# A change to a kernel

A Trainium2 kernel in Tile for eight cores. Each change is traced through the code before it is run; then its result is given, and at the end why.

## The inputs

From the reference program:

~~~python
D_MODEL = 1024
BATCH = 1
SEQ = 2048
DEPTH = 1
CTX_LEN = 256
GRID_W = 64
N_MIXERS = 4
BRANCH_W = D_MODEL // 2
MIX_W = N_MIXERS * BRANCH_W
HEAD_DIM = 64
N_HEADS_A = BRANCH_W // HEAD_DIM
A_CONV = 4
RG_C = 8.0
B_CONV = 3
C_CONV = 31
POOL_WINDOWS = (2, 4, 8, 16)
POOL_GROUP = BRANCH_W // len(POOL_WINDOWS)
N_IN_SLOTS = 11
IN_W = N_IN_SLOTS * BRANCH_W
RMS_EPS = 1e-6
LN_EPS = 1e-5
kernel_name = "hybrid_parallel_group_flow_backbone"
_drawn_inputs = setup_float32
def setup_float32(seed: int = 0) -> dict:
    key = jax.random.key(0)
    ks = jax.random.split(key, 26)
    f32 = jnp.float32
    nrm = lambda k, shape, s: jax.random.normal(k, shape, f32) * s
    u = jax.random.uniform(ks[12], (DEPTH, 2, BRANCH_W), f32, minval=0.9, maxval=0.999)
    pa = u ** (1.0 / RG_C)
    a_lam = jnp.log(pa) - jnp.log1p(-pa)
    return {
        "x": nrm(ks[0], (BATCH, SEQ, D_MODEL), 1.0),
        "c": nrm(ks[1], (BATCH, D_MODEL), 1.0),
        "ctx": nrm(ks[2], (BATCH, CTX_LEN, D_MODEL), 1.0),
        "c_ctx": nrm(ks[3], (D_MODEL,), 1.0),
        "mod_w": nrm(ks[4], (DEPTH, D_MODEL, 3 * D_MODEL), 0.5 * D_MODEL ** -0.5),
        "mod_b": nrm(ks[5], (DEPTH, 3 * D_MODEL), 0.02),
        "norm_g": 1.0 + nrm(ks[6], (DEPTH, D_MODEL), 0.05),
        "w_in": nrm(ks[7], (DEPTH, D_MODEL, IN_W), D_MODEL ** -0.5),
        "w_out": nrm(ks[8], (DEPTH, MIX_W, D_MODEL), MIX_W ** -0.5),
        "a_conv": nrm(ks[9], (DEPTH, 2, A_CONV, BRANCH_W), A_CONV ** -0.5),
        "a_wr": nrm(ks[10], (DEPTH, 2, N_HEADS_A, HEAD_DIM, HEAD_DIM), HEAD_DIM ** -0.5),
        "a_br": nrm(ks[11], (DEPTH, 2, BRANCH_W), 0.1),
        "a_wi": nrm(ks[13], (DEPTH, 2, N_HEADS_A, HEAD_DIM, HEAD_DIM), HEAD_DIM ** -0.5),
        "a_bi": nrm(ks[14], (DEPTH, 2, BRANCH_W), 0.1),
        "a_lam": a_lam,
        "b_conv": nrm(ks[15], (DEPTH, B_CONV, BRANCH_W), B_CONV ** -0.5),
        "c_conv": nrm(ks[16], (DEPTH, C_CONV, BRANCH_W), C_CONV ** -0.5),
        "c_ln_g": 1.0 + nrm(ks[17], (DEPTH, BRANCH_W), 0.05),
        "c_ln_b": nrm(ks[18], (DEPTH, BRANCH_W), 0.02),
        "c_pw": nrm(ks[19], (DEPTH, BRANCH_W, BRANCH_W), BRANCH_W ** -0.5),
        "c_pw_b": nrm(ks[20], (DEPTH, BRANCH_W), 0.02),
        "d_w": nrm(ks[21], (DEPTH, len(POOL_WINDOWS), POOL_GROUP, POOL_GROUP), POOL_GROUP ** -0.5),
        "d_b": nrm(ks[22], (DEPTH, len(POOL_WINDOWS), POOL_GROUP), 0.02),
        "d_scale": 1.0 + nrm(ks[23], (DEPTH, BRANCH_W), 0.1),
        "final_g": 1.0 + nrm(ks[24], (D_MODEL,), 0.05),
    }
def setup_float32(seed=0):
    import zlib
    import numpy as np
    out = dict(_drawn_inputs(seed))
    spreads = {}
    factors = {'ctx': 200.0,
     'a_br': 8.0,
     'a_bi': 5.6,
     'c_ln_g': 22.802,
     'c_ln_b': 55.519,
     'c_pw_b': 41.663,
     'd_b': 8.0,
     'd_scale': 6.321,
     'c_ctx': 2.73}
    for name, (base, spread) in spreads.items():
        noise = np.random.default_rng([zlib.crc32(name.encode()), seed]).standard_normal(out[name].shape)
        drawn = base * np.exp(spread * noise) if base else spread * noise
        out[name] = __import__('jax').numpy.asarray(drawn.astype(out[name].dtype))
    for name, factor in factors.items():
        out[name] = (out[name] * factor).astype(out[name].dtype)
    return out
def setup_inputs():
    return {k: jnp.asarray(v).astype(jnp.bfloat16) for k, v in setup_float32(0).items()}
~~~

## The kernel

This version passes the check below. Parts that the changes do not touch are left out, as marked.

~~~python
import numpy as np
from concourse import mybir
import concourse.bass as bass
from concourse.libnrt import PhysicalAddress, get_dma_mask_from_physical, logical_to_physical_core_id
F32 = mybir.dt.float32
BF = mybir.dt.bfloat16
AF = mybir.ActivationFunctionType
ALU = mybir.AluOpType
ET = mybir.EngineType
GRP = [list(range(8))]
ALL8 = ("core_a", "core_b", "hbm")
W = 512
VA, ZA, BB, BC, BV, ZB, CA, CG, ZC, DV, ZD = range(11)
NP = 4
def input_shard_spec():
    return {
        "x": (None, ALL8, None),
        "ctx": (None, ALL8, None),
        "mod_w": (None, None, ALL8),
        "mod_b": (None, ALL8),
        "a_conv": (None, None, None, ALL8),
        "a_wr": (None, None, ALL8, None, None),
        "a_wi": (None, None, ALL8, None, None),
        "a_br": (None, None, ALL8),
        "a_bi": (None, None, ALL8),
        "a_lam": (None, None, ALL8),
        "b_conv": (None, None, ALL8),
        "c_conv": (None, None, ALL8),
    }
def _pool_inv_counts():
    m = np.zeros((4, 32, 64), np.float32)
    for g, w in enumerate((2, 4, 8, 16)):
        def cnt(n):
            i = np.arange(n)
            return np.clip(i + w // 2, 0, n) - np.clip(i - w // 2, 0, n)
        m[g] = 1.0 / (np.outer(cnt(32), cnt(64)) * 4.0 ** (3 - g))
    return m.reshape(4, 2048)
def kernel(tc, ins, outs):
    nc = tc.nc
    inv_dram = nc.inline_tensor(_pool_inv_counts(), name="pool_inv")
    pid = nc.partition_id()
    with (
        tc.sbuf_pool(name="main", bufs=1) as P,
        tc.sbuf_pool(name="rot", bufs=2) as R2,
        tc.psum_pool(name="ps", bufs=1) as PS,
    ):
        with tc.manual_schedule(engines={ET.PE, ET.Activation, ET.DVE, ET.Pool, ET.SP}):
            _body(tc, nc, ins, outs[0][0], inv_dram, pid, P, R2, PS)
def _body(tc, nc, ins, out, inv_dram, pid, P, R2, PS):
    V, S, G_, T_, SP = nc.vector, nc.scalar, nc.gpsimd, nc.tensor, nc.sync
    def ip(name, shape=(128, 512)):
        return PS.tile(list(shape), F32, name=name, tag="ip", bufs=4)
    def cvp(name, shape=(128, 512)):
        return PS.tile(list(shape), F32, name=name, tag="cv", bufs=4)
    mod_all = P.tile([128, 8, 3, 2], F32, name="mod_all")
    hAB = P.tile([128, 8 * 8 * 288], BF, name="hAB")
    hX = [hAB[:, 4096 * p:4096 * p + 4096].rearrange("p (a r k c) -> p a r k c", a=2, r=8, k=8) for p in range(NP)]
    hXc = hAB[:, 16384:18432].rearrange("p (r k c) -> p r k c", r=8, k=8)
    fin = hAB[:, 0:16384].rearrange("p (r u d) -> p r u d", r=8, u=4)
    x1r = P.tile([128, 8, 256], BF, name="x1r")
    x2r = P.tile([128, 8, 256], BF, name="x2r")
    x3r = P.tile([128, 8, 128], BF, name="x3r")
    xo = P.tile([128, 2, 1024], BF, name="xo")
    xin = ins["x"][0].rearrange("(t p) d -> p t d", p=128)
    SP.dma_start(out=xo[:, 0], in_=xin[:, 0])
    cv = P.tile([128, 2, 8], BF, name="cv")
    S.dma_start(out=cv[:, 0], in_=ins["c"][0].rearrange("(p k) -> p k", k=8))
    S.dma_start(out=cv[:, 1], in_=ins["c_ctx"][:].rearrange("(p k) -> p k", k=8))
    S.preload_act_table_set("silu_and_others")
    rowsA = P.tile([16, 128], BF, name="rowsA")
    V.memset(rowsA[:], 0.0)
    mw = P.tile([128, 8, 384], BF, name="mw", tag="t8")
    SP.dma_start(out=mw[:], in_=ins["mod_w"][0].rearrange("(p k) n -> p k n", k=8))
    SP.dma_start(out=rowsA[8:11, :], in_=ins["mod_b"][0].rearrange("(r c) -> r c", c=128))
    SP.dma_start(out=rowsA[0:8, :], in_=ins["norm_g"][0].rearrange("(r c) -> r c", c=128))
    SP.dma_start(out=rowsA[11:12, :].rearrange("o (d c) -> o d c", d=2), in_=ins["a_lam"][:])
    idf = P.tile([128, 128], F32, name="idf")
    G_.memset(idf[:], 0.0)
    G_.affine_select(out=idf[:], in_=idf[:], compare_op=ALU.not_equal, fill=1.0,
                     base=0, pattern=[[-1, 128]], channel_multiplier=1)
    rows = P.tile([64, 128], BF, name="rows")
    V.memset(rows[:], 0.0)
    rows2 = P.tile([32, 128], BF, name="rows2")
    V.memset(rows2[:], 0.0)
    ident = P.tile([128, 128], BF, name="ident")
    cst = P.tile([128, 2], F32, name="cst")
    V.memset(cst[:, 0:1], -0.5)
    V.memset(cst[:, 1:2], 1024e-6)
    ident32 = P.tile([128, 128], BF, name="ident32")
    ss = P.tile([128, 6], F32, name="ss")
    V.memset(ss[:], 0.0)
    NX, CO, XO = 2320, 4, 268
    V2 = P.tile([128, NX], BF, name="V2", tag="V2")
    V.memset(V2[:, 0:XO], 0.0)
    V.memset(V2[:, XO + 2047:NX], 0.0)
    V.tensor_copy(ident[:], idf[:])
    V.tensor_scalar_mul(ident32[:], idf[:], 32.0)
    wr = P.tile([128, 2, 128], BF, name="wr")
    V.memset(wr[:], 0.0)
    Gd = P.tile([128, 48, 32], BF, name="Gd")
    U = P.tile([64, 2080], BF, name="U", tag="U")
    G_.memset(Gd[:], 0.0)
    G_.memset(U[:, 0:16], 0.0)
    G_.memset(U[:, 2062:2080], 0.0)
    win = ins["w_in"][0].rearrange("(k p) (s c) -> p k s c", p=128, s=11)
    def load_w(name, slots, q):
        t = P.tile([128, 8, len(slots), 64], BF, name=name, tag=name)
        for i, sl in enumerate(slots):
            q.dma_start(out=t[:, :, i], in_=win[:, :, sl, bass.ds(pid * 64, 64)])
        return t
    wDA = P.tile([128, 8, 4, 64], BF, name="wDA")
    def load_da(i):
        sl = (DV, ZD, ZA, VA)[i]
        SP.dma_start(out=wDA[:, :, i], in_=win[:, :, sl, bass.ds(pid * 64, 64)])
    load_da(0)
    load_da(1)
    SP.dma_start(out=xo[:, 1], in_=xin[:, 1])
    coll = tc.collective(replica_groups=GRP, shared_outs=[t[:] for t in (mod_all, hAB, x1r, x2r, x3r)], sems=18)
    with coll as cc:
        s_mod, s_h0, s_h0b, s_h1, s_h2, s_h3, s_hc, s_x1, s_x2, s_x3, *s_fs = cc.sems
        s_f = [s_fs[0:2], s_fs[2:4], s_fs[4:6], s_fs[6:8]]
        s_ha, s_h = [s_h0, s_h0b], [None, s_h1, s_h2, s_h3]
        junkt = P.tile([128, 2, 1024], BF, name="junkt", tag="x1s")
        rstd = P.tile([128, 4], F32, name="rstd")
        dg = P.tile([128, 3, 128], BF, name="dg")
        hT = P.tile([128, NP * 2, 8, 32], BF, name="hT", tag="hT")
        hC = P.tile([128, 8, 32], BF, name="hC", tag="hC")
        sc = P.tile([128, 8, 2], BF, name="sc")
        def sumsq(t):
            S.activation(junkt[:, t, 0:512], xo[:, t, 0:512], AF.Square, accum_out=ss[:, 2 * t:2 * t + 1])
            V.scalar_tensor_tensor(out=junkt[:, t, 512:1024], in0=xo[:, t, 512:1024], scalar=1.0, in1=xo[:, t, 512:1024],
                                   op0=ALU.mult, op1=ALU.mult, accum_out=ss[:, 2 * t + 1:2 * t + 2])
        def rs(t, n=128):
            V.tensor_scalar(out=ss[0:n, 2 * t + 1:2 * t + 2], in0=ss[0:n, 2 * t + 1:2 * t + 2],
                            scalar1=ss[0:n, 2 * t:2 * t + 1], scalar2=1024e-6, op0=ALU.add, op1=ALU.add)
            G_.tensor_tensor(out=rstd[0:n, t:t + 1], in0=ss[0:n, 2 * t + 1:2 * t + 2], in1=cst[0:n, 0:1], op=ALU.pow)
            V.tensor_scalar_mul(dg[0:n, t], ident32[0:n], rstd[0:n, t:t + 1])
        def transp(t):
            tps = []
            for h in range(2):
                tp = ip("tp", (128, 4, 128))
                tps.append(tp)
                for kk in range(4):
                    k = 4 * h + kk
                    T_.matmul(tp[:, kk], lhsT=xo[:, t, k * 128:(k + 1) * 128], rhs=dg[:, t], start=True, stop=True)
            for q0, q1 in ((0, 1), (1, 4)):
                for h in range(2):
                    (S.copy if h else V.tensor_copy)(
                        hT[:, 4 * t + q0:4 * t + q1, 4 * h:4 * h + 4].rearrange("p q k j -> p k q j"),
                        tps[h][:].rearrange("p k (q j) -> p k q j", j=32)[:, :, q0:q1])
        sumsq(0)
        S.activation(sc[:].rearrange("p k v -> p v k"), cv[:], AF.Silu)
        rs(0)
        transp(0)
        hold0 = P.tile([1, 2], BF, name="hold0")
        SP.dma_start(out=hold0[:], in_=hT[0:1, 0, 7, 30:32])
        load_da(2)
        load_da(3)
        cx = P.tile([32, 1024], BF, name="cx", tag="cx")
        SP.dma_start(out=cx[:], in_=ins["ctx"][0])
        pcp = cvp("pcp")
        T_.matmul(pcp[:, 0:16], lhsT=rowsA[:], rhs=ident[0:16, 0:16], start=True, stop=True)
        mps = cvp("mps")
        for m in range(3):
            for k in range(8):
                T_.matmul(mps[:, 2 * m:2 * m + 2], lhsT=mw[:, k, m * 128:(m + 1) * 128],
                          rhs=sc[:, k], start=k == 0, stop=k == 7)
        pcA = P.tile([128, 16], F32, name="pcA")
        V.tensor_copy(pcA[:], pcp[:, 0:16])
        mod = P.tile([128, 3, 2], F32, name="mod")
        V.tensor_tensor(out=mod[:], in0=mps[:, 0:6].rearrange("p (m v) -> p m v", v=2),
                        in1=pcA[:, 8:11].unsqueeze(2).to_broadcast([128, 3, 2]), op=ALU.add)
        cc.remote_dma_broadcast_einops(mod_all[:].rearrange("p r m v -> p r (m v)"),
                                       mod[:].rearrange("p m v -> p (m v)"),
                                       remote_sem=s_mod, repeat="R p c -> S p R c")
        cc.remote_dma_broadcast_einops(hX[0][:, 0], hT[:, 0], remote_sem=s_ha[0], repeat="R p k c -> S p R k c")
        cc.remote_dma_broadcast_einops(hX[0][:, 1], hT[:, 1], remote_sem=s_ha[1], repeat="R p k c -> S p R k c")
        sumsq(1)
        rs(1)
        transp(1)
        for p in range(1, NP):
            cc.remote_dma_broadcast_einops(hX[p], hT[:, 2 * p:2 * p + 2], remote_sem=s_h[p], repeat="R p a k c -> S p a R k c")
        cc.wait_inc(s_mod, 16, acquire=[mod_all[:]])
        mq = mod_all[:].rearrange("p r m v -> p (r m) v")
        shift = mq[:, 0:8]
        gate = mq[:, 16:24, 0]
        gs = P.tile([128, 8, 2], F32, name="gs")
        V.scalar_tensor_tensor(out=gs[:], in0=mq[:, 8:16], scalar=1.0,
                               in1=pcA[:, 0:8].unsqueeze(2).to_broadcast([128, 8, 2]), op0=ALU.add, op1=ALU.mult)
        bias = P.tile([128, 5, 2], F32, name="bias")
        wva = P.tile([128, 8, 64], BF, name="wva", tag="wva")
        def fold_bias(w, i0, n):
            bp = cvp("bp")
            for i in range(n):
                for k in range(8):
                    T_.matmul(bp[:, 2 * i:2 * i + 2], lhsT=w[:, k, 2 * i:2 * i + 2].rearrange("p s c -> p (s c)"),
                              rhs=shb[:, k], start=k == 0, stop=k == 7)
            V.tensor_copy(bias[:, i0:i0 + n].rearrange("p i v -> p (i v)"), bp[:, 0:2 * n])
        def fold_scale(w):
            for k in range(8):
                V.tensor_scalar_mul(w[:, k], w[:, k], gs[:, k, 0:1])
        wDAs = P.tile([128, 8, 4, 64], BF, name="wDAs", tag="Pb")
        for i in range(2):
            for k in range(8):
                V.tensor_scalar_mul(wDAs[:, k, 2 * i:2 * i + 2], wDA[:, k, 2 * i:2 * i + 2], gs[:, k, 0:1])
            if i == 0:
                shb = P.tile([128, 8, 2], BF, name="shb")
                V.tensor_copy(shb[:], shift)
        bD, bA, bC, bB1, bB2 = [bias[:, i, 0:1] for i in range(5)]
        def rows_in(dst, src):
            SP.dma_start(out=dst, in_=src)
        rows_in(rows[20:21, :].rearrange("o (d c) -> o d c", d=2), ins["a_br"][:])
        rows_in(rows[21:22, :].rearrange("o (d c) -> o d c", d=2), ins["a_bi"][:])
        for d in range(2):
            acv = ins["a_conv"][0, d].rearrange("(q e) c -> q e c", e=2)
            rows_in(rows[26 + 2 * d:28 + 2 * d, 64:128], acv[:, 0])
            rows_in(rows[26 + 2 * d:28 + 2 * d, 0:64], acv[:, 1])
        for d in range(2):
            rows_in(wr[64 * d:64 * d + 64, 0, 64 * d:64 * d + 64], ins["a_wr"][0, d, 0])
            rows_in(wr[64 * d:64 * d + 64, 1, 64 * d:64 * d + 64], ins["a_wi"][0, d, 0])
        wC = load_w("wC", (CA, CG), SP)
        cc4 = ins["c_conv"][0, 0:28].rearrange("(m s) c -> m s c", s=4)
        for g in range(2):
            rows_in(rows[30 + 8 * g:37 + 8 * g, :].rearrange("m (s c) -> m s c", s=4),
                    cc4[:, :, g * 32:(g + 1) * 32])
            rows_in(rows[37 + 8 * g:38 + 8 * g, 0:96].rearrange("m (s c) -> m s c", s=3),
                    ins["c_conv"][0:1, 28:31, g * 32:(g + 1) * 32])
        hold = P.tile([1, 2], BF, name="hold")
        SP.dma_start(out=hold[:], in_=hT[0:1, 7, 7, 30:32])
        wzc = P.tile([128, 8, 512], BF, name="wzc", tag="wo2")
        SP.dma_start(out=wzc[:], in_=ins["w_in"][0, :, ZC * W:(ZC + 1) * W].rearrange("(k p) c -> p k c", p=128))
        rows_in(rows2[0:4, :], ins["c_ln_g"][0].rearrange("(r c) -> r c", c=128))
        rows_in(rows2[4:8, :], ins["c_ln_b"][0].rearrange("(r c) -> r c", c=128))
        rows_in(rows2[8:12, :], ins["c_pw_b"][0].rearrange("(r c) -> r c", c=128))
        rows_in(rows2[12:16, :], ins["d_b"][0])
        rows_in(rows2[16:20, :], ins["d_scale"][0].rearrange("(r c) -> r c", c=128))
        rows_in(rows2[20:23, 0:64], ins["b_conv"][0])
        wB = load_w("wB", (BC, BV, ZB, BB), SP)
        inv = P.tile([128, 1024], F32, name="inv")
        for e in range(2):
            SP.dma_start(out=inv[64 * e:64 * e + 64],
                         in_=inv_dram[bass.ds(pid // 2, 1), 1024 * e:1024 * e + 1024].to_broadcast([64, 1024]))
        cpw = P.tile([128, 4, 512], BF, name="cpw")
        SP.dma_start(out=cpw[:], in_=ins["c_pw"][0].rearrange("(k p) e -> p k e", p=128))
        dw = P.tile([128, 4, 128], BF, name="dw")
        SP.dma_start(out=dw[:], in_=ins["d_w"][0].rearrange("g p e -> p g e"))
        fg = P.tile([128, 1024], BF, name="fg")
        SP.dma_start(out=fg[:], in_=ins["final_g"][:].unsqueeze(0).to_broadcast([128, 1024]))
        def seq(ap, p):
            return ap.rearrange("p (r q j) -> p r q j", q=4, j=64)[:, :, p]
        def proj(wt, i, p, a=None):
            ps = ip("ipj", (128, 8, 64))
            x = hX[p].rearrange("p a r k c -> p r k a c")
            for k in range(8):
                lw = wt[:, k, 2 * i:2 * i + 2].rearrange("p s c -> p (s c)")
                if a is None:
                    T_.matmul(ps[:].rearrange("p r (a c) -> p r a c", a=2), lhsT=lw, rhs=x[:, :, k],
                              start=k == 0, stop=k == 7)
                else:
                    T_.matmul(ps[:, :, 32 * a:32 * a + 32], lhsT=lw, rhs=x[:, :, k, a], start=k == 0, stop=k == 7)
            return ps
        V12 = P.tile([128, 2, 48, 32], F32, name="V12", tag="V12")
        dvb = P.tile([128, 16, 64], BF, name="dvb")
        x2s = P.tile([128, 8, 256], BF, name="x2s")
        x2f = x2s[:].rearrange("p s j -> p (s j)")
        sza = P.tile([64, 2048], BF, name="sza", tag="sza")
        def D_piece(p, a=None):
            ps = proj(wDAs, 0, p, a)
            if p == 0 and a == 0:
                fold_bias(wDA, 0, 2)
            c = slice(0, 64) if a is None else slice(32 * a, 32 * a + 32)
            for e in range(2) if a is None else (a,):
                o = Gd[64 * e:64 * e + 64, 8:40].rearrange("p (r q) c -> p r q c", q=4)[:, :, p]
                S.copy(o, ps[0:64, :, 32 * e:32 * e + 32])
            S.activation(seq(x2f[64:128], p)[:, :, c], ps[64:128, :, c], AF.Silu, bias=bD[64:128])
        def A_piece(p, a=None):
            ps = proj(wDAs, 1, p, a)
            c = slice(0, 64) if a is None else slice(32 * a, 32 * a + 32)
            S.activation(seq(sza[:], p)[:, :, c], ps[0:64, :, c], AF.Silu, bias=bA[0:64])
            V.tensor_scalar_add(seq(V2[64:128, XO:XO + 2048], p)[:, :, c], ps[64:128, :, c], bA[64:128])
            V.tensor_scalar_add(seq(V2[0:64, XO - 1:XO + 2047], p)[:, :, c], ps[64:128, :, c], bA[64:128])
        ones = P.tile([128, 128], BF, name="ones")
        V.memset(ones[:], 1.0)
        avg = P.tile([128, 128], BF, name="avg")
        V.memset(avg[:], 1.0 / 512)
        i64 = P.tile([128, 64], BF, name="i64")
        V.tensor_add(i64[:], idf[:, 0:64], idf[:, 64:128])
        i32 = P.tile([128, 32], BF, name="i32")
        V.tensor_add(i32[:], i64[:, 0:32], i64[:, 32:64])
        LNG, LNB, PWB, DB, DS, BCV = 64, 68, 72, 76, 80, 84
        BR, BI, ACV, CCV = 20, 21, 26, 30
        pc = P.tile([128, 96], F32, name="pc")
        hbr = P.tile([128, 2], F32, name="hbr")
        cA = P.tile([128, 4, 64], BF, name="cA")
        cC = P.tile([128, 16, 32], BF, name="cC")
        dgg = P.tile([128, 8, 128], BF, name="dgg", tag="uT")
        gbc = P.tile([128, 1024], BF, name="gbc")
        def gate_row():
            for hh in range(2):
                gp = cvp("gp")
                for k in range(4):
                    T_.matmul(gp[:, k * 128:(k + 1) * 128], lhsT=ones[:], rhs=dgg[:, hh * 4 + k], start=True, stop=True)
                S.copy(gbc[:, hh * 512:hh * 512 + 512], gp[:])
        def consts():
            pcq = cvp("pcq")
            T_.matmul(pcq[:, 0:64], lhsT=rows[:], rhs=ident[0:64, 0:64], start=True, stop=True)
            V.tensor_copy(pc[:, 0:64], pcq[:, 0:64])
            V.tensor_scalar_mul(hbr[:], pc[:, BR:BR + 2], 0.5)
            for j in range(4):
                V.tensor_scalar(out=cA[:, j], in0=i64[:], scalar1=pc[:, ACV + j:ACV + 1 + j], scalar2=0.5,
                                op0=ALU.mult, op1=ALU.mult)
        def consts_c():
            hcw = P.tile([128, 16], F32, name="hcw")
            V.tensor_scalar_mul(hcw[:], pc[:, CCV:CCV + 16], 0.5)
            V.tensor_tensor(out=cC[:], in0=i32[:].unsqueeze(1).to_broadcast([128, 16, 32]),
                            in1=hcw[:].unsqueeze(2).to_broadcast([128, 16, 32]), op=ALU.mult)
        H12 = P.tile([128, 2, 16, 80], F32, name="H12", tag="H12")
        ha_, hb_ = H12[:, 0], H12[:, 1]
        for p in range(NP):
            if p == 0:
                for a in range(2):
                    cc.wait_inc(s_ha[a], 16, acquire=[hX[0][:, a]])
                    D_piece(0, a)
                    A_piece(0, a)
            else:
                cc.wait_inc(s_h[p], 16, acquire=[hX[p]])
                D_piece(p)
                A_piece(p)
            if p == 0:
                S.activation(junkt[0:32, 0], cx[:], AF.Square, accum_out=ss[0:32, 4:5])
                rs(2, 32)
                tpc = cvp("tpc", (128, 8, 32))
                for k in range(8):
                    T_.matmul(tpc[:, k], lhsT=cx[:, k * 128:(k + 1) * 128], rhs=dg[0:32, 2, 0:32], start=True, stop=True)
                S.copy(hC[:], tpc[:])
                cc.remote_dma_broadcast_einops(hXc, hC[:], remote_sem=s_hc, repeat="R p k c -> S p R k c")
                G_.memset(H12[:, 0], 0.0)
                G_.memset(H12[:, 1], 0.0)
                for k in range(8):
                    G_.tensor_scalar(out=hT[:, :, k], in0=hT[:, :, k], scalar1=gs[:, k, 0:1], scalar2=shift[:, k, 0:1],
                                     op0=ALU.mult, op1=ALU.add)
                for k in range(8):
                    V.tensor_scalar_mul(dgg[:, k], ident[:], gate[:, k:k + 1])
            if p == 1:
                V.tensor_tensor(out=wva[:], in0=wDA[:, :, 3], in1=gs[:, :, 1:2].to_broadcast([128, 8, 64]), op=ALU.mult)
                gate_row()
            if p == 2:
                consts()
                fold_bias(wC, 2, 1)
                fold_scale(wC)
        LAMC = pcA[:, 11:12]
        spt = P.tile([128, 4], F32, name="spt")
        sp4, nsp4 = spt[:, 2:3], spt[:, 3:4]
        S.activation(spt[:, 0:1], LAMC, AF.Abs)
        S.preload_act_table_set("natural_log_exp_and_others")
        S.activation(spt[:, 0:1], spt[:, 0:1], AF.Exp, scale=-1.0)
        S.activation(spt[:, 0:1], spt[:, 0:1], AF.Ln, bias=1.0)
        V.tensor_scalar(out=spt[:, 1:2], in0=LAMC, scalar1=-1.0, scalar2=0.0, op0=ALU.mult, op1=ALU.max)
        V.tensor_scalar(out=sp4, in0=spt[:, 0:1], scalar1=spt[:, 1:2], scalar2=4.0, op0=ALU.add, op1=ALU.mult)
        V.tensor_scalar_mul(nsp4, sp4, -1.0)
        hbc = P.tile([128, 1], F32, name="hbc")
        V.tensor_scalar_mul(hbc[:], bC, 0.5)
        cc.wait_inc(s_hc, 16, acquire=[hXc])
        psc = cvp("psc", (128, 8, 32))
        for k in range(8):
            T_.matmul(psc[64:128], lhsT=wva[:, k], rhs=hXc[:, :, k], start=k == 0, stop=k == 7,
                      tile_position=(0, 64))
        cb = bias[64:128, 1, 1:2]
        V.tensor_scalar_add(V2[64:128, CO:CO + 256], psc[64:128].rearrange("p r j -> p (r j)"), cb)
        S.activation(V2[0:64, CO - 1:CO + 255], psc[64:128].rearrange("p r j -> p (r j)"), AF.Identity, bias=cb)
        szc = P.tile([128, 4, 256], BF, name="szc")
        def zc_own(h):
            zp = cvp("zp", (128, 2, 256))
            for m in range(2):
                for k in range(8):
                    T_.matmul(zp[:, m], lhsT=wzc[:, k, (2 * h + m) * 128:(2 * h + m + 1) * 128], rhs=hT[:, :, k],
                              start=k == 0, stop=k == 7)
            yield
            S.activation(szc[:, 2 * h:2 * h + 2], zp[:], AF.Silu)
            yield
        d1 = G_.snap((pid + 6) // 8)
        d2 = G_.snap(((pid + 4) // 8) * 2)
        d4 = G_.snap(((pid + 2) // 8) * 4)
        def step(dst, src, ax, lo, hi, d):
            n = hi - lo
            if d is None:
                a, b = slice(lo - 1, hi - 1), slice(lo, hi)
            else:
                a, b = bass.ds(lo - d, n), bass.ds(lo + d, n)
            if ax == 0:
                G_.tensor_add(dst[:, lo:hi], src[:, a], src[:, b])
            else:
                G_.tensor_add(dst[:, :, lo:hi], src[:, :, a], src[:, :, b])
        va_, vb_ = V12[:, 0], V12[:, 1]
        def pool_v():
            step(va_, Gd, 0, 1, 47, None)
            step(vb_, va_, 0, 2, 46, d1)
            step(va_, vb_, 0, 4, 44, d2)
            step(vb_, va_, 0, 8, 40, d4)
        def relayout(dst, src, c0):
            for rh in range(2):
                for ch in range(2):
                    SP.dma_start(out=dst[64 * rh:64 * rh + 64, :, c0 + 32 * ch:c0 + 32 + 32 * ch],
                                 in_=src[64 * ch:64 * ch + 64, 8 + 16 * rh:24 + 16 * rh, :])
        av = P.tile([128, 2304], F32, name="av", tag="av")
        bv = P.tile([128, 2304], BF, name="bv", tag="bv")
        tx = P.tile([128, 2, 2304], BF, name="tx", tag="tx")
        ti, xcb = tx[:, 0], tx[:, 1]
        yb = P.tile([128, 2304], BF, name="yb", tag="yb")
        chunks = [(0, 256, CO, 256)] + [(256 + 512 * j, 512, XO, 2048) for j in range(4)]
        def A_conv(i):
            j0, n, base, T = chunks[i]
            t0 = j0 if i == 0 else j0 - 256
            xp = cvp("xp")
            for s in range(2):
                c0 = base + t0 - 3 + 2 * s
                T_.matmul(xp[0:64, 0:n], lhsT=cA[:, s], rhs=V2[:, c0:c0 + n], start=s == 0, stop=s == 1)
                c0 = base + T - 1 - t0 + 2 * s
                T_.matmul(xp[64:128, 0:n], lhsT=cA[:, 2 + s], rhs=V2[:, c0:c0 - n:-1], start=s == 0, stop=s == 1)
            yield
            V.tensor_copy(xcb[:, j0:j0 + n], xp[:, 0:n])
            yield
        def A_gate(i):
# ... lines 424 to 432 left out
            S.activation(bv[:, js], av[:, js], AF.Tanh, scale=sp4, bias=sp4)
            V.scalar_tensor_tensor(out=ti[:, js], in0=ti[:, js], scalar=1.0, in1=xcb[:, js], op0=ALU.add, op1=ALU.mult)
            yield
        a2s = {}
        def A_exp(i):
            j0, n, base, T = chunks[i]
            js = slice(j0, j0 + n)
            S.activation(av[:, js], av[:, js], AF.Exp, scale=nsp4, bias=nsp4)
            a2 = P.tile([128, 512], F32, name="a2", tag="a2", bufs=5)
            a2s[i] = a2
            S.activation(a2[:, 0:n], av[:, js], AF.Square)
            V.scalar_tensor_tensor(out=a2[:, 0:n], in0=a2[:, 0:n], scalar=1.0, in1=bv[:, js], op0=ALU.add, op1=ALU.mult)
        def A_sqrt(i):
            n = chunks[i][1]
            S.activation(a2s[i][:, 0:n], a2s[i][:, 0:n], AF.Sqrt)
        def A_scan(i):
            j0, n, base, T = chunks[i]
            js = slice(j0, j0 + n)
            V.tensor_mul(a2s[i][:, 0:n], a2s[i][:, 0:n], ti[:, js])
            V.tensor_tensor_scan(out=yb[:, js], data0=av[:, js], data1=a2s[i][:, 0:n],
                                 initial=0.0 if i == 0 else yb[:, j0 - 1:j0], op0=ALU.mult, op1=ALU.add)
        ys = yb[:, 256:2304]
        x1s = P.tile([128, 8, 256], BF, name="x1s", tag="x1s")
        x1f = x1s[:].rearrange("p s j -> p (s j)")
        def A_out(jp):
            yp = cvp("yp")
            for e in range(2):
                c = 1024 * jp + 512 * e
                T_.matmul(yp[64 * e:64 * e + 64], lhsT=ident[:, 0:64], rhs=ys[:, c:c + 512], start=True, stop=False,
                          tile_position=(0, 64 * e))
            for e in range(2):
                c0 = 2047 - 1024 * jp - 512 * e
                rv = ys[:, c0:c0 - 512:-1] if c0 >= 512 else ys[:, c0::-1]
                T_.matmul(yp[64 * e:64 * e + 64], lhsT=ident[:, 64:128], rhs=rv, start=False, stop=True,
                          tile_position=(0, 64 * e))
            yield
# ... lines 469 to 472 left out
        def C_piece(p):
            ps = proj(wC, 0, p)
            yield
            tg = R2.tile([64, 8, 64], BF, name="tg")
            S.activation(tg[:], ps[64:128], AF.Tanh, scale=0.5, bias=hbc[64:128])
            V.tensor_scalar_add(tg[:], tg[:], 1.0)
            V.scalar_tensor_tensor(out=seq(U[:, 15:15 + 2048], p), in0=ps[0:64], scalar=bC[0:64], in1=tg[:],
                                   op0=ALU.add, op1=ALU.mult)
            yield
        U4 = P.tile([128, 2, 2076], BF, name="U4", tag="t8")
        x3s = P.tile([128, 8, 128], BF, name="x3s")
        def C_spread():
            for s in range(4):
                for g in range(2):
                    SP.dma_start(out=U4[s * 32:(s + 1) * 32, g], in_=U[g * 32:(g + 1) * 32, s:s + 2076])
        def C_conv(q):
            up = cvp("up", (128, 4, 128))
            for m in range(8):
                for h in range(2):
                    for g in range(2):
                        l0 = h * 64 + g * 32
                        c0 = q * 1024 + h * 128 + 4 * m
                        rhs = U4[:, g, c0:c0 + 896].rearrange("p (r j) -> p r j", j=128)[:, 0::2]
                        T_.matmul(up[l0:l0 + 32], lhsT=cC[:, g * 8 + m], rhs=rhs, start=m == 0, stop=m == 7,
                                  tile_position=(0, l0))
            S.copy(x3s[:, 4 * q:4 * q + 4], up[:])
        tbz = P.tile([128, 2, 8, 64], BF, name="tbz")
        def B1_piece(p):
            ps = proj(wB, 0, p)
            yield
            tb = R2.tile([64, 8, 64], BF, name="tb")
            V.tensor_scalar_add(tb[:], ps[64:128], bB1[64:128])
            V.scalar_tensor_tensor(out=seq(Pb[:, 1:2049], p), in0=ps[0:64], scalar=bB1[0:64], in1=tb[:],
                                   op0=ALU.add, op1=ALU.mult)
            yield
        def B_conv(jp):
            bp = cvp("bp")
            for s in range(3):
                for e in range(2):
                    c = 1024 * jp + 512 * e + s
                    T_.matmul(bp[64 - 64 * e:128 - 64 * e], lhsT=cB[:, s], rhs=Pb[:, c:c + 512],
                              start=s == 0, stop=s == 2, tile_position=(0, 64 - 64 * e))
            for e in range(2):
                c = 1024 * jp + 512 * e
                S.copy(x1f[64:128, c:c + 512], bp[64 - 64 * e:128 - 64 * e])
        def B2_piece(p):
            ps = proj(wB, 1, p)
            yield
            o = tbz[64:128, p % 2]
            S.activation(o, ps[0:64], AF.Silu, bias=bB2[0:64])
            V.scalar_tensor_tensor(out=o, in0=ps[64:128], scalar=bB2[64:128], in1=o, op0=ALU.add, op1=ALU.mult)
            V.tensor_mul(seq(x1f[64:128], p), seq(x1f[64:128], p), o)
            yield
        wod = ins["w_out"][0]
        wo = [None] * 4
        def load_wo(i, tag):
            wo[i] = P.tile([128, 4, 1024], BF, name="wo%d" % i, tag=tag)
            if i >= 2:
                SP.dma_start(out=wo[i][:], in_=wod[512 * i:512 * i + 512].rearrange("(k p) e -> p k e", p=128))
            else:
                for s in range(2):
                    SP.dma_start(out=wo[i][64 * s:64 * s + 64],
                                 in_=wod[512 * s + 256 * i:512 * s + 256 * i + 256].rearrange("(r c) e -> c r e", c=64))
        def gate_wo(i, e=V, bs=range(4)):
            for b in bs:
                e.tensor_mul(wo[i][:, b], wo[i][:, b], gbc[:])
# ... lines 539 to 545 left out
        step(hb_, ha_, 1, 8, 72, d4)
        G_.tensor_mul(ha_[:, :, 8:72], hb_[:, :, 8:72], inv[:].rearrange("p (r c) -> p r c", c=64))
        for rh in range(2):
            l = slice(64 * rh, 64 * rh + 64)
# ... lines 550 to 558 left out
        Pb = P.tile([64, 2050], BF, name="Pb", tag="Pb")
        V.memset(Pb[:, 0:1], 0.0)
        V.memset(Pb[:, 2049:2050], 0.0)
        def run(*gens):
            for g in gens:
                next(g)
        run(cp[0])
        run(av_[1], av_[0])
        run(av_[1], av_[0])
        fold_bias(wB, 3, 2)
        run(ag[1], ag[0])
        run(ag[1])
        run(cp[0])
        run(av_[2], cp[1], av_[2])
        fold_scale(wB)
        run(ag[0])
        A_exp(0)
# ... lines 576 to 590 left out
        pcr = cvp("pcr")
        T_.matmul(pcr[:, 0:32], lhsT=rows2[:], rhs=ident[0:32, 0:32], start=True, stop=True)
        A_exp(3)
        A_exp(4)
        run(b1[2], b1[2])
        V.tensor_copy(pc[:, 64:96], pcr[:, 0:32])
        cB = P.tile([64, 3, 64], BF, name="cB")
        for j in range(3):
            V.tensor_scalar_mul(cB[:, j], i64[0:64], pc[0:64, BCV + j:BCV + 1 + j])
        for i in range(5):
            A_sqrt(i)
# ... lines 602 to 608 left out
        C_conv(1)
        cc.remote_dma_broadcast_einops(x3r[:], x3s[:], remote_sem=s_x3, rearrange="R p (S a) c -> S p (R a) c")
        cc.wait_inc(s_x3, 16, acquire=[x3r[:]])
        cc.remote_dma_broadcast_einops(x2r[:], x2s[:], remote_sem=s_x2, rearrange="R p (S a) c -> S p (R a) c")
        cc.wait_inc(s_x2, 16, acquire=[x2r[:]])
        run(zo[1])
        A_scan(2)
# ... lines 616 to 620 left out
        fgq = P.tile([128, 512], BF, name="fgq", tag="dvb")
        pair = P.tile([128, 128], F32, name="pair", tag="V2")
        for h in range(2):
            V.tensor_scalar_mul(fgq[64 * h:64 * h + 64], fg[64 * h:64 * h + 64, 512 * h:512 * h + 512], 32.0)
            V.tensor_add(pair[:, 64 * h:64 * h + 64], idf[:, 0:64], idf[:, 64:128])
        onesf = P.tile([128, 128], F32, name="onesf", tag="hC")
        V.memset(onesf[:], 1.0)
        dbs = P.tile([128, 4], F32, name="dbs")
        V.tensor_mul(dbs[:], pc[:, DB:DB + 4], pc[:, DS:DS + 4])
        load_wo(3, "V12")
        uT = P.tile([128, 4, 256], BF, name="uT", tag="uT")
        x3v = x3r[:].rearrange("p (g e) t -> p g e t", e=2)
        for e in range(2):
            for h in range(2):
                SP.dma_start(out=uT[64 * e:64 * e + 64, :, h * 128:h * 128 + 128], in_=x3v[64 * h:64 * h + 64, :, e])
        pT = P.tile([128, 4, 256], BF, name="pT", tag="wC")
        szd = P.tile([128, 4, 256], BF, name="szd", tag="hT")
        x2v = x2r[:].rearrange("p (g e) t -> p g e t", e=2)
        for e in range(2):
            SP.dma_start(out=pT[64 * e:64 * e + 64], in_=x2v[0:64, :, e])
            SP.dma_start(out=szd[64 * e:64 * e + 64], in_=x2v[64:128, :, e])
        load_wo(2, "wo2")
        load_wo(0, "av")
        load_wo(1, "tx")
# ... lines 645 to 647 left out
        for k in range(4):
            T_.matmul(mp[:, 0:256], lhsT=avg[:], rhs=uT[:, k], start=k == 0, stop=k == 3)
        uc = P.tile([128, 4, 256], F32, name="uc", tag="U")
        V.tensor_tensor(out=uc[:], in0=uT[:], in1=mp[:, 0:256].unsqueeze(1).to_broadcast([128, 4, 256]), op=ALU.subtract)
        run(b2[0], b2[1])
        usq = P.tile([128, 4, 256], BF, name="usq", tag="cx")
# ... lines 654 to 656 left out
        for t in range(2):
            for k in range(4):
                T_.matmul(vp[:, t:t + 1], lhsT=usq[:, k, t * 128:t * 128 + 128], rhs=avg[:, 0:1], start=k == 0, stop=k == 3)
        lr = P.tile([128, 2], F32, name="lr")
        V.tensor_scalar_add(lr[:], vp[:, 0:2], 1e-5)
        G_.tensor_tensor(out=lr[:], in0=lr[:], in1=cst[:, 0:1].to_broadcast([128, 2]), op=ALU.pow)
        gate_wo(2, G_)
        run(ao[1], b2[1], b2[2])
        dgl = P.tile([128, 2, 128], F32, name="dgl", tag="wva")
        for t in range(2):
            V.tensor_scalar_mul(dgl[:, t], idf[:], lr[:, t:t + 1])
        run(ao[0])
        lb = cvp("lb")
        for t in range(2):
            T_.matmul(lb[:, t * 128:t * 128 + 128], lhsT=onesf[:], rhs=dgl[:, t], start=True, stop=True)
        V.tensor_tensor(out=uc[:], in0=uc[:], in1=lb[:, 0:256].unsqueeze(1).to_broadcast([128, 4, 256]), op=ALU.mult)
        run(b2[2], b2[3], ao[1])
        su = P.tile([128, 4, 256], BF, name="su", tag="uT")
# ... lines 675 to 677 left out
        cc.remote_dma_broadcast_einops(x1r[:], x1s[:], remote_sem=s_x1, rearrange="R p (S a) c -> S p (R a) c")
        cc.wait_inc(s_x1, 16, acquire=[x1r[:]])
        catD = P.tile([128, 4, 256], BF, name="catD", tag="sza")
        for h in range(2):
# ... lines 682 to 685 left out
            for gg in range(2):
                g = 2 * h + gg
                tq = P.tile([128, 256], BF, name="tq", tag="tq", bufs=4)
# ... lines 689 to 692 left out
        def resid(u):
            op = ip("op")
            ops.append(op)
            for h in range(2):
                T_.matmul(op[64 * h:64 * h + 64], lhsT=ident[:, 64 * (u % 2):64 * (u % 2) + 64],
                          rhs=xo[:, u // 2, h * 512:h * 512 + 512], start=True, stop=False, tile_position=(0, 64 * h))
        def outp(u, lhs, w, last=False):
            for h in range(2):
                T_.matmul(ops[u][64 * h:64 * h + 64], lhsT=lhs[:, u * 64:u * 64 + 64], rhs=w[:, h * 512:h * 512 + 512],
                          start=False, stop=last, tile_position=(0, 64 * h))
        def out_d(u):
            for g in range(4):
                outp(u, catD[:, g], wo[3][:, g])
        def out_c(u):
            for g in range(4):
                outp(u, catC[:, g], wo[2][:, g])
        for u in range(3):
            resid(u)
        catC = P.tile([128, 4, 256], BF, name="catC", tag="cx")
# ... lines 712 to 724 left out
        j3 = P.tile([128, 512], BF, name="j3", tag="bv")
        fs = P.tile([128, 4, 2], F32, name="fs")
        ov = out.rearrange("(r u t) (h d) -> u h t r d", u=4, t=64, h=2)
        def finish(u):
# ... lines 729 to 736 left out
            for arm in tc.SwitchCoreId([ET.Pool, ET.SP], n=256):
# ... lines 738 to 743 left out
                else:
                    for f in range(2):
                        total = 0
                        for r in range(max(1, 4 * f), 4 * f + 4):
                            src = logical_to_physical_core_id(arm.logical + r, arm.node_id_4, trn_type="TRN2")
                            total += bin(get_dma_mask_from_physical(src, arm.pa.phys)).count("1")
                        cc.wait_inc(s_f[u][f], total, acquire=[fin[:, max(1, 4 * f):4 * f + 4, u]])
                        for h in range(2):
                            SP.dma_start(out=ov[u, h, :, 4 * f:4 * f + 4], in_=fin[64 * h:64 * h + 64, 4 * f:4 * f + 4, u])
            yield
        fin_ = [finish(u) for u in range(4)]
        def out_x(u, prev=None):
            for r in range(8):
                if r == 4 and prev is not None:
                    run(prev)
                outp(u, x1r[:, r], wo[r // 4][:, r % 4], last=r == 7)
            run(fin_[u])
# ... lines 761 to 771 left out
~~~

## The check

Each version is built for the chip and then run in the instruction-level simulator with its race detector on. The run must end, and the outputs must be finite and agree with the reference within bounds. A version can fail by a data race, a semaphore race, a deadlock, NaN or inf, wrong values, a read of memory that it has not written, or a refusal by the build. The simulator fills memory that was never written with NaN and refuses most reads of bytes that still belong to an earlier tile. Tile gives a tile its slot at its first write; tiles of one tag take their slots in the order in which the code first writes them, while other ready work may be reordered; a deadlock over slots is found when the kernel is built. The race detector takes semaphore waits and drains, with what follows from them, as order. Queue order serves between TensorE's matmuls and transposes, except in the row-tile case below; on another engine it does not order a compute instruction's write after an earlier compute instruction's read, whatever the distance. It also counts as data races, when nothing orders them, two engines on one PSUM bank and 32-partition quadrant, reads included; two matmuls from different row tiles of one tiling mode into one bank and quadrant; and two Pool instructions in which different Q7 cores both read or both write the same 16 partitions, the cores being counted from each operand's start partition. A wait on an engine's compute instruction covers its earlier compute instructions. Most reads of SBUF or PSUM bytes last written under another tensor's name are refused, padding included.

## Change 1, to the kernel above

~~~diff
--- before.py
+++ after.py
@@ -73,7 +73,6 @@
     SP.dma_start(out=mw[:], in_=ins["mod_w"][0].rearrange("(p k) n -> p k n", k=8))
     SP.dma_start(out=rowsA[8:11, :], in_=ins["mod_b"][0].rearrange("(r c) -> r c", c=128))
     SP.dma_start(out=rowsA[0:8, :], in_=ins["norm_g"][0].rearrange("(r c) -> r c", c=128))
-    SP.dma_start(out=rowsA[11:12, :].rearrange("o (d c) -> o d c", d=2), in_=ins["a_lam"][:])
     idf = P.tile([128, 128], F32, name="idf")
     G_.memset(idf[:], 0.0)
     G_.affine_select(out=idf[:], in_=idf[:], compare_op=ALU.not_equal, fill=1.0,
@@ -114,7 +113,6 @@
         SP.dma_start(out=wDA[:, :, i], in_=win[:, :, sl, bass.ds(pid * 64, 64)])
     load_da(0)
     load_da(1)
-    SP.dma_start(out=xo[:, 1], in_=xin[:, 1])
     coll = tc.collective(replica_groups=GRP, shared_outs=[t[:] for t in (mod_all, hAB, x1r, x2r, x3r)], sems=18)
     with coll as cc:
         s_mod, s_h0, s_h0b, s_h1, s_h2, s_h3, s_hc, s_x1, s_x2, s_x3, *s_fs = cc.sems
@@ -156,6 +154,7 @@
         SP.dma_start(out=hold0[:], in_=hT[0:1, 0, 7, 30:32])
         load_da(2)
         load_da(3)
+        SP.dma_start(out=xo[:, 1], in_=xin[:, 1])
         cx = P.tile([32, 1024], BF, name="cx", tag="cx")
         SP.dma_start(out=cx[:], in_=ins["ctx"][0])
         pcp = cvp("pcp")
@@ -170,16 +169,12 @@
         mod = P.tile([128, 3, 2], F32, name="mod")
         V.tensor_tensor(out=mod[:], in0=mps[:, 0:6].rearrange("p (m v) -> p m v", v=2),
                         in1=pcA[:, 8:11].unsqueeze(2).to_broadcast([128, 3, 2]), op=ALU.add)
+        cc.remote_dma_broadcast_einops(hX[0][:, 0], hT[:, 0], remote_sem=s_ha[0], repeat="R p k c -> S p R k c")
         cc.remote_dma_broadcast_einops(mod_all[:].rearrange("p r m v -> p r (m v)"),
                                        mod[:].rearrange("p m v -> p (m v)"),
                                        remote_sem=s_mod, repeat="R p c -> S p R c")
-        cc.remote_dma_broadcast_einops(hX[0][:, 0], hT[:, 0], remote_sem=s_ha[0], repeat="R p k c -> S p R k c")
         cc.remote_dma_broadcast_einops(hX[0][:, 1], hT[:, 1], remote_sem=s_ha[1], repeat="R p k c -> S p R k c")
-        sumsq(1)
-        rs(1)
-        transp(1)
-        for p in range(1, NP):
-            cc.remote_dma_broadcast_einops(hX[p], hT[:, 2 * p:2 * p + 2], remote_sem=s_h[p], repeat="R p a k c -> S p a R k c")
+        cc.remote_dma_broadcast_einops(hX[1], hT[:, 2:4], remote_sem=s_h[1], repeat="R p a k c -> S p a R k c")
         cc.wait_inc(s_mod, 16, acquire=[mod_all[:]])
         mq = mod_all[:].rearrange("p r m v -> p (r m) v")
         shift = mq[:, 0:8]
@@ -209,6 +204,7 @@
         bD, bA, bC, bB1, bB2 = [bias[:, i, 0:1] for i in range(5)]
         def rows_in(dst, src):
             SP.dma_start(out=dst, in_=src)
+        rows_in(rows[46:47, :].rearrange("o (d c) -> o d c", d=2), ins["a_lam"][:])
         rows_in(rows[20:21, :].rearrange("o (d c) -> o d c", d=2), ins["a_br"][:])
         rows_in(rows[21:22, :].rearrange("o (d c) -> o d c", d=2), ins["a_bi"][:])
         for d in range(2):
@@ -279,14 +275,6 @@
             S.activation(seq(sza[:], p)[:, :, c], ps[0:64, :, c], AF.Silu, bias=bA[0:64])
             V.tensor_scalar_add(seq(V2[64:128, XO:XO + 2048], p)[:, :, c], ps[64:128, :, c], bA[64:128])
             V.tensor_scalar_add(seq(V2[0:64, XO - 1:XO + 2047], p)[:, :, c], ps[64:128, :, c], bA[64:128])
-        ones = P.tile([128, 128], BF, name="ones")
-        V.memset(ones[:], 1.0)
-        avg = P.tile([128, 128], BF, name="avg")
-        V.memset(avg[:], 1.0 / 512)
-        i64 = P.tile([128, 64], BF, name="i64")
-        V.tensor_add(i64[:], idf[:, 0:64], idf[:, 64:128])
-        i32 = P.tile([128, 32], BF, name="i32")
-        V.tensor_add(i32[:], i64[:, 0:32], i64[:, 32:64])
         LNG, LNB, PWB, DB, DS, BCV = 64, 68, 72, 76, 80, 84
         BR, BI, ACV, CCV = 20, 21, 26, 30
         pc = P.tile([128, 96], F32, name="pc")
@@ -322,6 +310,13 @@
                     cc.wait_inc(s_ha[a], 16, acquire=[hX[0][:, a]])
                     D_piece(0, a)
                     A_piece(0, a)
+                    if a == 0:
+                        sumsq(1)
+                        rs(1)
+                transp(1)
+                for q in (2, 3):
+                    cc.remote_dma_broadcast_einops(hX[q], hT[:, 2 * q:2 * q + 2], remote_sem=s_h[q],
+                                                   repeat="R p a k c -> S p a R k c")
             else:
                 cc.wait_inc(s_h[p], 16, acquire=[hX[p]])
                 D_piece(p)
@@ -329,6 +324,18 @@
             if p == 0:
                 S.activation(junkt[0:32, 0], cx[:], AF.Square, accum_out=ss[0:32, 4:5])
                 rs(2, 32)
+                ones = P.tile([128, 128], BF, name="ones")
+                V.memset(ones[:], 1.0)
+                avg = P.tile([128, 128], BF, name="avg")
+                V.memset(avg[:], 1.0 / 512)
+                i64 = P.tile([128, 64], BF, name="i64")
+                V.tensor_add(i64[:], idf[:, 0:64], idf[:, 64:128])
+                i32 = P.tile([128, 32], BF, name="i32")
+                V.tensor_add(i32[:], i64[:, 0:32], i64[:, 32:64])
+                for k in range(8):
+                    V.tensor_scalar_mul(dgg[:, k], ident[:], gate[:, k:k + 1])
+            if p == 1:
+                V.tensor_tensor(out=wva[:], in0=wDA[:, :, 3], in1=gs[:, :, 1:2].to_broadcast([128, 8, 64]), op=ALU.mult)
                 tpc = cvp("tpc", (128, 8, 32))
                 for k in range(8):
                     T_.matmul(tpc[:, k], lhsT=cx[:, k * 128:(k + 1) * 128], rhs=dg[0:32, 2, 0:32], start=True, stop=True)
@@ -339,16 +346,12 @@
                 for k in range(8):
                     G_.tensor_scalar(out=hT[:, :, k], in0=hT[:, :, k], scalar1=gs[:, k, 0:1], scalar2=shift[:, k, 0:1],
                                      op0=ALU.mult, op1=ALU.add)
-                for k in range(8):
-                    V.tensor_scalar_mul(dgg[:, k], ident[:], gate[:, k:k + 1])
-            if p == 1:
-                V.tensor_tensor(out=wva[:], in0=wDA[:, :, 3], in1=gs[:, :, 1:2].to_broadcast([128, 8, 64]), op=ALU.mult)
                 gate_row()
             if p == 2:
                 consts()
                 fold_bias(wC, 2, 1)
                 fold_scale(wC)
-        LAMC = pcA[:, 11:12]
+        LAMC = pc[:, 46:47]
         spt = P.tile([128, 4], F32, name="spt")
         sp4, nsp4 = spt[:, 2:3], spt[:, 3:4]
         S.activation(spt[:, 0:1], LAMC, AF.Abs)
~~~

### Trace

1. The diff, hunk by hunk.
- Hunk 1 drops the DMA of `a_lam` into `rowsA[11:12, :]`.
- Hunk 2 drops the early load of `xo[:, 1]`; hunk 3 puts it on SP after `load_da(3)`.
- Hunk 4 sends `hX[0][:, 0]` ahead of `mod_all`. It removes `sumsq(1)`, `rs(1)`, `transp(1)` and the broadcasts for p = 1..3, and keeps only the one for `hX[1]` from `hT[:, 2:4]`.
- Hunk 5 loads `a_lam` into `rows[46:47, :]`.
- Hunk 6 removes the writes of `ones`, `avg`, `i64`, `i32`; hunk 8 puts them in the p == 0 block.
- Hunk 7 places `sumsq(1)`, `rs(1)` after piece (0, 0), then `transp(1)` and the broadcasts of q = 2, 3 after piece (0, 1).
- Hunks 8 and 9 move the `dgg` fill ahead within p == 0, and move `tpc`, `hC`, the `H12` memsets and the in-place scaling of `hT` to p == 1.
- Hunk 9 also makes `LAMC = pc[:, 46:47]`.

2. `a_lam`. Is row 46 free? `CCV` is 30. The loads fill `rows[30:37]`, `rows[37:38]` for g = 0 and `rows[38:45]`, `rows[45:46]` for g = 1, so 30 to 45 are taken and 46 is free. `V.memset(rows[:], 0.0)` precedes the DMA. `consts()` at p == 2 transposes `rows` through `ident[0:64, 0:64]` and copies columns 0 to 63 into `pc`. `LAMC` is first read after the loop, so column 46 holds the value. The row view is 1 x 2 x 64, matching the sharded `a_lam`. In `rowsA`, row 11 now keeps its memset zero, and `pcA[:, 11]` has no printed reader left.

3. `xo[:, 1]`. Its first reader is now `sumsq(1)` at p == 0, after the load in the code, so Tile supplies the wait. `resid` reads it far later. Nothing in `transp(0)` reads it. The SP queue ahead of it holds `hold0`, which waits on `transp(0)`; `transp(0)` needs only `xo[:, 0]`, so there is no cycle.

4. The broadcast of `hX[1]`. Does its source exist? `transp(0)` writes `hT[:, 4 * t + q0:4 * t + q1]` with t = 0 and ranges (0, 1) and (1, 4), hence blocks 0 to 3. `hT[:, 2:4]` is complete. For q = 2 and 3 the sources are blocks 4:6 and 6:8, which `transp(1)` writes in the lines just above those sends.

5. Can the cores lock one another? Each core sends `s_ha[0]`, `s_mod`, `s_ha[1]`, `s_h[1]` before it waits on `s_mod`. It waits on `s_ha[0]`, `s_ha[1]`, then sends `s_h[2]`, `s_h[3]`, then waits on `s_h[1]`. At p == 1 it sends `s_hc`, and only then waits on `s_h[2]`. No wait precedes the sends that its peers need. Each semaphore still has one sender pattern and one wait of 16.

6. Every other reader of `hT` must be looked at, since blocks 4 to 7 are now written much later in the code. `hold0` reads `hT[0:1, 0, 7, 30:32]`, block 0, written by `transp(0)`. The second one is untouched by the diff: `SP.dma_start(out=hold[:], in_=hT[0:1, 7, 7, 30:32])`. It stands after the `c_conv` rows and before `wzc`, above the loop over p.

7. Who writes block 7 before that DMA? Block 7 is t = 1, q = 3, from the copy with (q0, q1) = (1, 4), giving `hT[:, 5:8]`. Index k = 7 falls in h = 1, so `S.copy` writes it. That copy is now issued in the p == 0 iteration, after `hold` in the code. The tile `hT` is the first of tag "hT", with no memset, and `transp(0)` touches only blocks 0 to 3. Its slot exists from that write, so the tile itself is allocated, but these four bytes on partition 0 have no writer under any name seen.

8. Could reordering save the read? Tile takes dependencies in the order of the code: the DMA is the reader first, and the later `S.copy` becomes a write after a read that must wait for it. So the order is fixed the wrong way, on every core. The DMA reads bytes still at the simulator's NaN fill. No cycle follows, as `hold` waits on nothing unwritten; its former role of holding `wzc` back until the second half of `hT` is also gone. `hold` has no printed reader, so the NaN does not travel to an output through it, but the read itself counts under the check.

9. The in-place scaling of `hT` on Pool now runs at p == 1. It follows the broadcasts of all four pairs in the code, whose local reads of `hT` Tile orders before a write. `zc_own`, its consumer, is created later still. `hT` and `gs` are in SBUF, legal for Pool.

10. PSUM tags. The order of "cv" allocations stays `pcp`, `mps`, `bp`, `tpc`, `gp`, `gp`, `pcq`. In "ip", `transp(1)` takes two tiles after the four of pieces (0, 0) and (0, 1); each earlier tile is released by its copies, activations or Vector adds, which precede it. Nothing holds a slot across the loop.

11. Constants. `ones` and `dgg` are written at p == 0, ahead of `gate_row` at p == 1. `i64` is written before `consts()` at p == 2 uses it. `i32` and `avg` have printed readers only after p == 0. `ss[:, 2:4]` was memset before `sumsq(1)` and the `junkt` halves used for t = 1 and for `cx` are distinct. `rs(2, 32)` still precedes `tpc`, and `wva` is filled before `psc` reads it. These all close.

12. Weighing: the moves of data, semaphores and PSUM hold together. The one fault is the stale `hold` DMA, a read of four bytes of `hT` block 7 that nothing has written, met on every schedule early in the run. The forecast is a refused read of unwritten memory. The remaining doubt is whether a DMA of NaN fill into a scratch tile that nothing reads is caught.

Verdict before the run: it reads memory that it has not written, or goes out of bounds (chance of passing: 22 in 100).

### Result

The version read memory that it had not written, or went out of bounds.

~~~text
concourse.bass_interp.WorkerFailure: Worker process crashed during simulation: 1 (exit code 1), 2 (exit code 1), 3 (exit code 1), 4 (exit code 1), 5 (exit code 1), 6 (exit code 1), 7 (exit code 1), 8 (exit code 1)
Worker 1 raised RuntimeError: Attempt to read data for sbuf tensor hT_166 (id: 30) accessed memory that's uninitialized
(The other workers' errors are in this exception's `raised`, and on stderr.)
~~~

## Trying a fix

Steps 6 to 8 found this fault: the message's `hT_166` is `hT`, and the read is the `hold` DMA of block 7, whose writer, `transp(1)`, now follows it. Block 3, complete after `transp(0)`, gives `hold` written bytes and leaves the delayed half of `hT` where the change put it.

~~~diff
--- before.py
+++ after.py
@@ -223,5 +223,5 @@
                     ins["c_conv"][0:1, 28:31, g * 32:(g + 1) * 32])
         hold = P.tile([1, 2], BF, name="hold")
-        SP.dma_start(out=hold[:], in_=hT[0:1, 7, 7, 30:32])
+        SP.dma_start(out=hold[:], in_=hT[0:1, 3, 7, 30:32])
         wzc = P.tile([128, 8, 512], BF, name="wzc", tag="wo2")
         SP.dma_start(out=wzc[:], in_=ins["w_in"][0, :, ZC * W:(ZC + 1) * W].rearrange("(k p) c -> p k c", p=128))
~~~

`transp(0)` writes blocks 1 to 3 of `hT`, and its `S.copy` covers k = 4 to 7, so block 3 at k = 7 is initialized before `hold`. The source stays four bytes, no tile or semaphore is added, and the later Pool scaling of `hT` waits for this read. The wait is already met by `hold0`'s kind of dependency, so no cycle arises. What remains is a second fault that the early stop hid, perhaps in left-out lines. Chance of passing: 88 in 100.

The patched version passed the check.

The pass confirms that the message came from `hold` and that no second fault was hidden behind it; the patched version was not run on a chip. The patch cures the fault. It gives up holding `wzc` and the later SP loads back until `transp(1)`; issuing `hold` and those loads after it would keep that. The forecast's "already met by `hold0`'s kind of dependency" is false: `hold0` needs the (0, 1) copy, `hold` the (1, 4) copy.

## Why change 1 failed

Tile takes dependencies in code order: a read placed above the only writer of its bytes waits for no writer, and the later write has to follow the read. That the simulator refuses never-written bytes comes from the stated check. In the passing kernel `transp(1)` stood above the DMA and protected it.

On a chip (not run) the DMA would copy stale bytes into `hold`, which no printed line reads, so as far as the printed lines show only the checker objects.

The trace in hindsight. The forecast before the run was right. Steps 6 to 8 decided it, by the true cause.

Step 5 is false where it says "No wait precedes the sends that its peers need": the sends of q = 2, 3 stand after the waits on `s_mod` and `s_ha`, as the step itself lists. Its conclusion holds, since `cc.wait_inc` stops no engine by itself here and makes this core's later accesses to the acquired buffers wait, and the sends that those waits count stand before them on every core.

The first result settles step 12's doubt: a DMA from unwritten bytes into a scratch tile without a printed reader is refused. The patched version's pass bears out its "one fault".

To carry over. When a block that writes part of a tile is moved later, list every read of that part between the old place and the new one, including small DMAs that serve only to hold back a queue.
